# A change to a kernel

A Trainium2 kernel in Tile for eight cores. Each change is traced through the code before it is run; then its result is given, and at the end why.

## The inputs

From the reference program:

~~~python
D_MODEL = 1024
BATCH = 1
SEQ = 512
DEPTH = 2
GROUP_WIDTH = D_MODEL // 4
N_GROUP_HEADS = 4
HEAD_DIM = GROUP_WIDTH // N_GROUP_HEADS
SC_KERNEL = 3
CF_KERNEL = 31
FFN_KERNEL = 3
MOBA_BLOCK = 256
MOBA_TOPK = 3
QUERY_BLOCK = 128
ROPE_THETA = 500000.0
ROPE_DIM = HEAD_DIM // 4
MLA_Q_RANK = 3 * GROUP_WIDTH // 2
MLA_KV_RANK = GROUP_WIDTH // 2
MLA_NOPE_DIM = HEAD_DIM
MLA_ROPE_DIM = HEAD_DIM // 2
MLA_V_DIM = HEAD_DIM
D_FF = ((8 * D_MODEL // 3 + 127) // 128) * 128
EPS = 1e-6
NEG = -1e30
SC_COLS = 3 * GROUP_WIDTH
CF_COLS = 2 * GROUP_WIDTH
MOBA_COLS = 3 * GROUP_WIDTH
MLA_COLS = MLA_Q_RANK + MLA_KV_RANK + MLA_ROPE_DIM
IN_COLS = SC_COLS + CF_COLS + MOBA_COLS + MLA_COLS
SPLITS = (SC_COLS, SC_COLS + CF_COLS, SC_COLS + CF_COLS + MOBA_COLS)
MIX_WIDTH = 4 * GROUP_WIDTH
kernel_name = "hybrid_parallel_conv_moba_mla_block"
_drawn_inputs = setup_float32
def setup_float32(seed: int = 0) -> dict:
    key = jax.random.key(0)
    ks = jax.random.split(key, 20)
    f32 = jnp.float32
    def nrm(k, shape, scale):
        return jax.random.normal(k, shape, f32) * scale
    def gain(k, shape):
        return 1.0 + 0.02 * jax.random.normal(k, shape, f32)
    L = DEPTH
    return {
        "x": jax.random.normal(ks[0], (BATCH, SEQ, D_MODEL), f32),
        "norm_mix_pre": gain(ks[1], (L, D_MODEL)),
        "norm_mix_post": gain(ks[2], (L, D_MODEL)),
        "norm_ffn_pre": gain(ks[3], (L, D_MODEL)),
        "norm_ffn_post": gain(ks[4], (L, D_MODEL)),
        "w_in": nrm(ks[5], (L, D_MODEL, IN_COLS), D_MODEL ** -0.5),
        "conv_a": nrm(ks[6], (L, SC_KERNEL, GROUP_WIDTH), SC_KERNEL ** -0.5),
        "conv_b": nrm(ks[7], (L, CF_KERNEL, GROUP_WIDTH), CF_KERNEL ** -0.5),
        "conv_b_bias": nrm(ks[8], (L, GROUP_WIDTH), 0.01),
        "ln_b_gain": gain(ks[9], (L, GROUP_WIDTH)),
        "ln_b_bias": nrm(ks[10], (L, GROUP_WIDTH), 0.01),
        "mla_q_norm": gain(ks[11], (L, MLA_Q_RANK)),
        "mla_kv_norm": gain(ks[12], (L, MLA_KV_RANK)),
        "w_uq": nrm(ks[13], (L, MLA_Q_RANK, N_GROUP_HEADS * (MLA_NOPE_DIM + MLA_ROPE_DIM)), MLA_Q_RANK ** -0.5),
        "w_ukv": nrm(ks[14], (L, MLA_KV_RANK, N_GROUP_HEADS * (MLA_NOPE_DIM + MLA_V_DIM)), MLA_KV_RANK ** -0.5),
        "w_out": nrm(ks[15], (L, MIX_WIDTH, D_MODEL), MIX_WIDTH ** -0.5),
        "w_ffn_up": nrm(ks[16], (L, D_MODEL, 2 * D_FF), D_MODEL ** -0.5),
        "conv_ffn": nrm(ks[17], (L, FFN_KERNEL, 2 * D_FF), FFN_KERNEL ** -0.5),
        "w_ffn_down": nrm(ks[18], (L, D_FF, D_MODEL), D_FF ** -0.5),
    }
def setup_float32(seed=0):
    import zlib
    import numpy as np
    out = dict(_drawn_inputs(seed))
    spreads = {}
    factors = {'norm_ffn_post': 3.274,
     'conv_b_bias': 4.33,
     'ln_b_gain': 10.462,
     'ln_b_bias': 35.045,
     'mla_q_norm': 8.0,
     'mla_kv_norm': 8.0}
    for name, (base, spread) in spreads.items():
        noise = np.random.default_rng([zlib.crc32(name.encode()), seed]).standard_normal(out[name].shape)
        drawn = base * np.exp(spread * noise) if base else spread * noise
        out[name] = __import__('jax').numpy.asarray(drawn.astype(out[name].dtype))
    for name, factor in factors.items():
        out[name] = (out[name] * factor).astype(out[name].dtype)
    return out
def setup_inputs():
    return {k: jnp.asarray(v).astype(jnp.bfloat16) for k, v in setup_float32(0).items()}
~~~

## The kernel

This version passes the check below. Parts that the changes do not touch are left out, as marked.

~~~python
import numpy as np
import ml_dtypes
from concourse import bass, mybir
BF = mybir.dt.bfloat16
F32 = mybir.dt.float32
F16 = mybir.dt.float16
ALU = mybir.AluOpType
ACT = mybir.ActivationFunctionType
AX = mybir.AxisListType
G8 = [list(range(8))]
ALLX = ("core_a", "core_b", "hbm")
HEADX = ("core_a", "core_b")
D = 1024
S = 512
# ... lines 15 to 28 left out
def _tables():
# ... lines 30 to 45 left out
    own = [rows[:, s, :].reshape(-1) for s in range(2)]
# ... lines 47 to 60 left out
    tm = np.concatenate([np.stack(mt), np.stack(mq2)], axis=2)
    return dict(
        tf=np.ascontiguousarray(tf).astype(np.float16),
        tm=np.ascontiguousarray(tm).astype(ml_dtypes.bfloat16),
    )
def kernel(tc, ins, outs):
    nc = tc.nc
    V, A, P, T = nc.vector, nc.scalar, nc.gpsimd, nc.tensor
    out = outs[0]
    import contextlib
    es = contextlib.ExitStack()
    with es:
        es.enter_context(tc.manual_schedule())
        cst = es.enter_context(tc.sbuf_pool(name="cst", bufs=1))
        wk = es.enter_context(tc.sbuf_pool(name="wk", bufs=1))
        rot2 = es.enter_context(tc.sbuf_pool(name="rot2", bufs=2))
        pmm = es.enter_context(tc.psum_pool(name="pmm", bufs=4))
        psm = es.enter_context(tc.psum_pool(name="psm", bufs=1))
        pac = es.enter_context(tc.psum_pool(name="pac", bufs=1))
        pwm = es.enter_context(tc.psum_pool(name="pwm", bufs=1))
        def mmt(shape=(128, 512), dt=F32, name="mm"):
            return pmm.tile(list(shape), dt, name=name, tag="mm")
# ... lines 83 to 85 left out
                for h in range(2)
            ]
        def smt(shape, dt=F32, name="sm"):
            return psm.tile(list(shape), dt, name=name, tag="sm")
        pidS = nc.sync.partition_id()
# ... lines 91 to 96 stand in the diff
        nc.sync.dma_start(out=xin[:], in_=ins["x"][0, :, :])
        stN = cst.tile([16, 128], BF, name="stN")
        nc.scalar.dma_start(out=stN[:], in_=ins["norm_mix_pre"][:, :].rearrange("l (k p) -> (l k) p", p=128))
        stQ = cst.tile([8, 128], BF, name="stQ")
        nc.scalar.dma_start(out=stQ[0:6, :], in_=ins["mla_q_norm"][:, :].rearrange("l (k p) -> (l k) p", p=128))
        nc.scalar.dma_start(out=stQ[6:8, :], in_=ins["mla_kv_norm"][:, :])
        A.preload_act_table_set("natural_log_exp_and_others")
        ident = cst.tile([128, 128], BF, name="ident")
# ... lines 105 to 110 stand in the diff
        stL = cst.tile([4, 256], BF, name="stL")
        stF = cst.tile([12, 352], BF, name="stF")
        ones = cst.tile([128, 128], BF, name="ones")
        V.memset(ones[:], 1.0)
        nJ = cst.tile([128, 128], BF, name="nJ")
        V.memset(nJ[:], -1.0 / 256)
        cen = cst.tile([128, 128], BF, name="cen")
        V.tensor_tensor(out=cen[:], in0=ident[:], in1=nJ[:], op=ALU.add)
        nid = cst.tile([128, 128], BF, name="nid")
        V.tensor_scalar(nid[:], ident[:], -1.0, None, ALU.mult)
# ... lines 121 to 124 left out
        W = []
        for l in range(L):
            w = {}
            w["T"] = cst.tile([128, 8, 3, 128], BF, name=f"wT{l}")
# ... lines 129 to 134 left out
            W.append(w)
        hS = pidS // 2
        def gate(dst, src):
            P.tensor_copy(dst, src)
        def load_m(l):
# ... lines 140 to 162 stand in the diff
            w = W[l]
            V.tensor_copy(w["M"][:, :, 544:560], w["M"][:, :, 528:544])
            V.tensor_copy(w["M"][:, :, 560:576], w["M"][:, :, 512:528])
        def rot_uq(l):
            w = W[l]
            V.tensor_copy(w["UQ"][:, :, 96:112], w["UQ"][:, :, 80:96])
            V.tensor_copy(w["UQ"][:, :, 112:128], w["UQ"][:, :, 64:80])
        def load_out(l):
            w = W[l]
            wo = ins["w_out"][l, :, :]
# ... lines 173 to 177 left out
        def load_up(l):
            w = W[l]
            wu = ins["w_ffn_up"][l, :, :].rearrange("(k p) n -> p k n", p=128)
            nc.sync.dma_start(out=w["U"][:, :, 0:352], in_=wu[:, :, bass.ds(pidS * 352, 352)])
            nc.sync.dma_start(out=w["U"][:, :, 352:704], in_=wu[:, :, bass.ds(pidS * 352 + 2816, 352)])
        def load_down(l):
            w = W[l]
            wd = ins["w_ffn_down"][l, :, :]
            nc.sync.dma_start(out=w["D"][:, 0:2, :], in_=wd[0:256, :].rearrange("(t p) n -> p t n", p=128))
            nc.sync.dma_start(out=w["D"][0:96, 2, :], in_=wd[256:352, :])
        tabf = cst.tile([128, 1920], F16, name="tabf")
        tabm = cst.tile([128, 320], BF, name="tabm")
        def load_tabf():
            nc.sync.dma_start(out=tabf[64:128, :], in_=dr["tf"][bass.ds(pidS, 1), :, :].rearrange("a p f -> (a p) f"))
        kt = tabf[:, 0:1088]
        cq = tabf[:, 1088:1600]
        mq = tabf[:, 1600:1856]
        mr = tabf[:, 1856:1920]
# ... lines 196 to 208 stand in the diff
            T.transpose(out=xtp[:, k, :], in_=xin[:, 128 * k : 128 * k + 128], identity=ident[0:64, 0:64])
        colsN = cst.tile([128, 16], F32, name="colsN")
        tp = smt([128, 16], BF, name="tpn")
        T.transpose(out=tp[:], in_=stN[:], identity=ident[0:16, 0:16])
        V.tensor_copy(colsN[:], tp[:])
        colsQ = cst.tile([128, 8], F32, name="colsQ")
        identh = cst.tile([128, 128], F16, name="identh")
        colsB = cst.tile([128, 48], F32, name="colsB")
        def gcol(n, l):
            t, o = (colsN, 8 * l) if n == 0 else (colsB, 16 * (n - 1) + 8 * l)
            return t[:, o : o + 8].unsqueeze(2).to_broadcast([128, 8, 64])
        xs = rot2.tile([128, 8, 64], BF, name="xs", tag="xs")
# ... lines 221 to 234 stand in the diff
        colsL = cst.tile([128, 2, 4], F32, name="colsL")
        def prep_colsA():
            tp = smt([128, 8], BF, name="tpq")
            T.transpose(out=tp[:], in_=stQ[:], identity=ident[0:8, 0:8])
            V.tensor_copy(colsQ[:], tp[:])
            tp = smt([64, 70], BF, name="tpa")
            T.transpose(out=tp[:], in_=stA[:], identity=ident[0:70, 0:70])
# ... lines 242 to 247 left out
            V.tensor_copy(identh[:], ident[:])
        def prep_late():
            stL2 = cst.tile([4, 2, 128], BF, name="stL2")
            V.tensor_copy(stL2[:].rearrange("q b (r p) -> q b r p", r=8), stL[:].rearrange("q (r b p) -> q b r p", r=8, b=2))
            tp = smt([128, 2, 4], BF, name="tpl")
            for b in range(2):
                T.transpose(out=tp[:, b, :], in_=stL2[:, b, :], identity=ident[0:4, 0:4])
            V.tensor_copy(colsL[:], tp[:])
            tf = smt([128, 3, 12], BF, name="tpf")
            for t in range(3):
                kt_ = 128 if t < 2 else 96
                T.transpose(out=tf[0:kt_, t, :], in_=stF[:, 128 * t : 128 * t + kt_], identity=ident[0:12, 0:12])
            V.tensor_copy(colsF[:, 0:2, :], tf[:, 0:2, :])
            V.tensor_copy(colsF[0:96, 2, :], tf[0:96, 2, :])
            tp = smt([128, 48], BF, name="tpb")
            T.transpose(out=tp[:], in_=stB[:], identity=ident[0:48, 0:48])
            V.tensor_copy(colsB[:], tp[:])
        Dg = []
        for l in range(L):
            Dg.append(dict(
                ff=cst.tile([128, 9, 128], BF, name=f"dff{l}"),
                ca=cst.tile([32, 3, 32], BF, name=f"dca{l}"),
# ... lines 270 to 274 left out
                E.tensor_scalar(Dg[l]["ca"][:, tap, :], ident[0:32, 0:32], colsA[0:32, 3 * l + tap : 1 + 3 * l + tap], None, ALU.mult)
            for m in range(8):
                E.tensor_scalar(Dg[l]["cb"][:, m, :], id4[:], colsC[:, l, m : m + 1], None, ALU.mult)
        def prep_ff(l, lo, hi, E):
            for i in range(lo, hi):
                half, t = divmod(i, 3)
# ... lines 281 to 288 left out
        vpad = cst.tile([32, 514], F16, name="vpad")
# ... lines 290 to 294 left out
        Vm = cst.tile([128, 4, 128], BF, name="Vm")
        VM = cst.tile([128, 4, 128], BF, name="VM")
# ... lines 297 to 306 left out
        def warm(n, cols=128):
            for _ in range(n):
                T.matmul(out=wsc[:, 0:cols], lhsT=ident[:], rhs=ones[:, 0:cols], start=True, stop=True)
# ... lines 310 to 318 left out
        class RstdX:
            def __init__(s, x):
                s.x = x
                s.sq = rot2.tile([128, 8, 64], BF, name="sq", tag="sq")
            def square(s, h):
                hs = slice(4 * h, 4 * h + 4)
                A.activation(out=s.sq[:, hs, :], in_=s.x[:, hs, :], func=ACT.Square)
            def sum(s):
                s.ps = smt([128, 64])
                colsum(s.sq, range(8), s.ps[:], 8)
            def keep(s):
                s.v = wk.tile([128, 64], F32, name="ssq")
                V.tensor_copy(s.v[:], s.ps[:])
            def rstd(s):
                r = rot2.tile([128, 64], F32, name="r", tag="r")
                rstd_of(r[:], s.ps[:], 1024)
                return r
        def post(x, yps, n, l, nxt):
# ... lines 337 to 341 left out
            if nxt is not None:
                xa = wk.tile([128, 8, 64], F32, name="xa", tag="xgm0" if nxt[0] else "xgf0")
                V.tensor_tensor(out=xa[:], in0=x[:], in1=gcol(*nxt), op=ALU.mult)
            for h in range(2):
                A.activation(out=sq[:, H[h], :], in_=yps[h], func=ACT.Square)
                V.tensor_tensor(out=yg[:, H[h], :], in0=yps[h], in1=gcol(n, l)[:, H[h], :], op=ALU.mult)
            warm(5)
            colsum(sq, range(0, 4), ps[:], 8)
            warm(3)
# ... lines 351 to 354 left out
            xs = rot2.tile([128, 8, 64], F16 if nxt == (0, 1) else BF, name="xs", tag="xs")
# ... lines 356 to 358 left out
            for h in range(2):
                if nxt is not None:
                    V.tensor_tensor(out=yn[:, H[h], :], in0=yg[:, H[h], :], in1=gcol(*nxt)[:, H[h], :], op=ALU.mult)
            for h in range(2):
                V.tensor_tensor(out=yn[:, H[h], :], in0=yn[:, H[h], :], in1=bc(r[:])[:, H[h], :], op=ALU.mult)
                V.tensor_tensor(out=xs[:, H[h], :], in0=xa[:, H[h], :], in1=yn[:, H[h], :], op=ALU.add)
            if nxt is not None:
                for h in range(2):
# ... lines 367 to 375 stand in the diff
                        xg[h][:], xs[:, 4 * h : 4 * h + 4, :].rearrange("p k m -> p (k m)"),
                        remote_sem=cc.sems[h], repeat="R p f -> S p R f")
                r = rfn()
                inc2 = cc.remote_dma_broadcast_einops(rg[:], r[:], remote_sem=cc.sems[2], repeat="R p f -> S p R f")
                for h in range(2):
                    cc.wait_inc(cc.sems[h], inc, acquire=[xg[h][:]])
                cc.wait_inc(cc.sems[2], inc2, acquire=[rg[:]])
            return xg, rg, r
        def xk(xg, k):
            return xg[k // 4][:, :, 64 * (k % 4) : 64 * (k % 4) + 64]
        offs = [0, 256, 448, 576]
        class Attn:
            def __init__(s, qT, kT, Vt, scale, Y2, ob, rc):
                s.qT, s.kT, s.Vt, s.scale, s.Y2, s.ob = qT, kT, Vt, scale, Y2, ob
                s.diag = wk.tile([128, 2, 128], BF, name=f"diag{ob}")
                s.pT = wk.tile([128, 640], BF, name=f"pT{ob}")
                s.rc = rc
            def smax(s, t):
                N = 256 * (t + 1)
                sp = mmt(name="sp")
                T.matmul(out=sp[:, 0:N], lhsT=s.qT[:, 128 * t : 128 * t + 128], rhs=s.kT[:, 0:N], start=True, stop=False)
                T.matmul(out=sp[:, N - 256 : N], lhsT=ident[:], rhs=mskS, start=False, stop=True)
                m = rot2.tile([128, 1], F32, name="mx", tag="mx")
                V.reduce_max(out=m[:], in_=sp[:, 0:N], axis=AX.X)
                A.activation(out=s.diag[:, t, :], in_=nid[:], func=ACT.Copy, scale=m[:])
            def probs(s, gi):
                g = ((0, 1), (2, 3))[gi]
                st = mmt(name="st")
                g0 = offs[g[0]]
                for kb in g:
                    q0 = 64 * kb
                    o0 = offs[kb] - g0
# ... lines 408 to 414 stand in the diff
            def pv(s):
                s.ov = mmt((128, 256), name="ov")
                for kb in range(4):
                    q0 = 64 * kb
                    T.matmul(out=s.ov[:, q0:256], lhsT=s.Vt[:, kb, :], rhs=s.pT[:, offs[kb] : offs[kb] + 256 - q0],
                             start=(kb == 0), stop=(kb == 3))
            def norm(s):
                ob, db = s.ob, 64 - s.ob
                rc = s.rc[ob : ob + 64, :]
                A.activation(out=rc, in_=s.ov[db : db + 64, :], func=ACT.Ln)
                A.activation(out=rc, in_=rc, func=ACT.Exp, scale=-1.0)
# ... lines 426 to 436 stand in the diff
            Ep = {}
            def proj(t, ks):
                if t not in Ep:
                    Ep[t] = mmt()
                for k in ks:
                    T.matmul(out=Ep[t][:].rearrange("p (r m) -> p r m", r=8), lhsT=w["T"][:, k, t, :], rhs=xk(xg, k), start=(k == 0), stop=(k == 7))
            def evict(t):
                e = wk.tile([128, 512], F16, name=f"E{t}")
                V.tensor_tensor(out=e[:], in0=Ep[t][:], in1=rgf, op=ALU.mult)
# ... lines 446 to 453 left out
            def zsum():
                for k in range(3):
                    T.matmul(out=zps[:, 0, :], lhsT=ones[:], rhs=csq[:, k, :], start=(k == 0), stop=(k == 2))
                T.matmul(out=zps[:, 1, :], lhsT=ones[:], rhs=csq[:, 3, :], start=True, stop=True)
# ... lines 458 to 460 left out
            kr = wk.tile([128, 64], F16, name="kr")
            def zgain():
                V.tensor_tensor(out=k1[64:96, :], in0=zm[64:96, 4, :], in1=mr[64:96, :], op=ALU.mult)
                V.tensor_tensor(out=k2[64:96, :], in0=zm[96:128, 4, :], in1=mr[96:128, :], op=ALU.mult)
                V.tensor_tensor(out=zg[:, 0:3, :], in0=zm[:, 0:3, :], in1=colsQ[:, 3 * l : 3 * l + 3].unsqueeze(2).to_broadcast([128, 3, 64]), op=ALU.mult)
                V.tensor_scalar(zg[:, 3, :], zm[:, 3, :], colsQ[:, 6 + l : 7 + l], None, ALU.mult)
            lnq = wk.tile([128, 2, 64], F32, name="lnq")
            rq = wk.tile([128, 2, 64], F32, name="rq")
# ... lines 469 to 479 stand in the diff
                    hs = slice(4 * h, 4 * h + 4)
                    V.tensor_tensor(out=h16[:, hs, :], in0=xgf[:, hs, :], in1=bc(r[:])[:, hs, :], op=ALU.mult)
                rot_in(0)
                prep_colsA()
                prep_conv(0, V)
                warm(10)
                own_down(h16)
                A.activation(out=csq[:], in_=zm[:, 0:4, :], func=ACT.Square)
                warm(6)
# ... lines 489 to 491 left out
                A.activation(out=lnq[:, 0, :], in_=zps[:, 0, :], func=ACT.Ln, scale=1.0 / 384, bias=epsc[:])
                A.activation(out=lnq[:, 1, :], in_=zps[:, 1, :], func=ACT.Ln, scale=1.0 / 128, bias=epsc[:])
            else:
                def rfn():
                    rs.square(0)
                    own_down(xs)
                    A.activation(out=csq[:], in_=zm[:, 0:4, :], func=ACT.Square)
                    rs.square(1)
                    warm(6)
                    zsum()
                    warm(2)
                    rs.sum()
                    zgain()
                    rs.keep()
                    return rs.rstd()
                xg, rg, r = gather_x(xs, rfn, "m", F16)
                rgf = rg[:].rearrange("p r m -> p (r m)")
                proj(1, range(8))
                ms = wk.tile([128, 2, 64], F32, name="ms")
                for i, n in enumerate((384, 128)):
                    V.scalar_tensor_tensor(out=ms[:, i, :], in0=rs.v[:], scalar=n * EPS / 1024, in1=zps[:, i, :], op0=ALU.mult, op1=ALU.add)
# ... lines 513 to 524 left out
            kg = wk.tile([128, 512], F16, name="kg")
            with tc.collective(replica_groups=G8, shared_outs=[mg[:], mkv[:], kg[64:96, :]], sems=1) as cc:
                i1 = cc.remote_dma_broadcast_einops(kg[64:96, :], kr[64:96, :], remote_sem=cc.sems[0], repeat="R p m -> S p (R m)")
                i1 += cc.remote_dma_broadcast_einops(mkv[:], m1[:, 3, :], remote_sem=cc.sems[0], repeat="R p m -> S p (R m)")
                i1 += cc.remote_dma_broadcast_einops(mg[:], m1[:, 0:3, :].rearrange("p k m -> p (k m)"), remote_sem=cc.sems[0], repeat="R p f -> S p R f")
                cc.wait_inc(cc.sems[0], i1, acquire=[mg[:], mkv[:], kg[64:96, :]])
# ... lines 531 to 535 left out
            E2 = evict(1)
# ... lines 537 to 539 left out
            A.activation(out=th[32:64, :], in_=gl[32:64, :], func=ACT.Exp, scale=-1.0)
            A.activation(out=th[32:64, :], in_=th[32:64, :], func=ACT.Ln, bias=1.0)
            A.activation(out=th[32:64, :], in_=th[32:64, :], func=ACT.Exp, scale=-1.0)
            E1 = evict(0)
            rk = mmt(name="rk")
            T.matmul(out=rk[64:128, :], lhsT=kt[64:128, 1024:1088], rhs=E2[64:128, :], start=True, stop=True)
            proj(2, range(8))
            rq_ = mmt(name="rqp")
            T.matmul(out=rq_[64:128, :], lhsT=kt[64:128, 1024:1088], rhs=E1[64:128, :], start=True, stop=True)
            t2 = wk.tile([128, 512], BF, name="t2", tag="t2")
            kT = wk.tile([128, 512], F16, name="kT", tag="kT")
            V.tensor_tensor(out=kT[64:128, :], in0=E2[64:128, :], in1=kt[64:128, 0:512], op=ALU.mult)
            V.tensor_tensor(out=t2[64:128, :], in0=rk[64:128, :], in1=kt[64:128, 512:1024], op=ALU.mult)
            V.tensor_tensor(out=kT[64:128, :], in0=kT[64:128, :], in1=t2[64:128, :], op=ALU.add)
            V.tensor_tensor(out=ush[0:32, 30:542], in0=E1[32:64, :], in1=th[32:64, :], op=ALU.mult)
            for j in range(1, 4):
                if j == 3:
                    V.tensor_copy(ush[32 * j : 32 * j + 32, 30 - j : 542 - j], ush[0:32, 30:542])
                else:
                    A.copy(out=ush[32 * j : 32 * j + 32, 30 - j : 542 - j], in_=ush[0:32, 30:542])
            q2 = wk.tile([128, 256], BF, name="q2")
            qT = wk.tile([128, 256], F16, name="qT")
            V.tensor_tensor(out=own256(qT[64:128, :]), in0=own(E1[64:128, :]), in1=own256(cq[64:128, 0:256]), op=ALU.mult)
            V.tensor_tensor(out=own256(q2[64:128, :]), in0=own(rq_[64:128, :]), in1=own256(cq[64:128, 256:512]), op=ALU.mult)
            V.tensor_tensor(out=qT[64:128, :], in0=qT[64:128, :], in1=q2[64:128, :], op=ALU.add)
            E3 = evict(2)
            qp = mmt(name="qp")
            for j in range(3):
                T.matmul(out=qp[:].rearrange("p (r m) -> p r m", r=8), lhsT=w["UQ"][:, j, :], rhs=mg[:, :, 64 * j : 64 * j + 64], start=(j == 0), stop=(j == 2))
            kp = mmt(name="kp")
            T.matmul(out=kp[0:64, :], lhsT=w["UKV"][:, 0:64], rhs=mkv[:], start=True, stop=True)
            A.copy(out=kg[0:64, :], in_=kp[0:64, :])
# ... lines 572 to 584 stand in the diff
            Y1b = wk.tile([64, 512], F16, name="Y1b")
            A.activation(out=Y1b[32:64, :], in_=cp2[32:64, :], func=ACT.Identity, bias=colsA[32:64, 68 + l : 69 + l])
            y1b = wk.tile([128, 2, 64], F16, name="y1b")
            with tc.collective(replica_groups=G8, shared_outs=[y1b[:]], sems=1) as cc:
                i1 = cc.remote_dma_broadcast_einops(y1b[:], Y1b[32:64, :], remote_sem=cc.sems[0], rearrange="R (a p) (S m) -> S (R p) a m", sizes=dict(a=2))
# ... lines 590 to 634 stand in the diff
            rstd_of(rl[:], lps, 256)
            xz = wk.tile([128, 2, 64], F32, name="xz")
            tl = wk.tile([128, 2, 64], F32, name="tl")
            for a in range(2):
                V.scalar_tensor_tensor(out=xz[:, a, :], in0=xc[:, a, :], scalar=colsL[:, a, l : l + 1], in1=rl[:], op0=ALU.mult, op1=ALU.mult)
# ... lines 640 to 642 left out
            ma.norm()
            A.activation(out=tl[:], in_=tl[:], func=ACT.Exp, scale=-1.0)
            ml.norm()
            y2g = wk.tile([128, 8, 32], F16, name="y2g")
            with tc.collective(replica_groups=G8, shared_outs=[y2g[:]], sems=1) as cc:
                i1 = cc.remote_dma_broadcast_einops(y2g[:], Y2[:], remote_sem=cc.sems[0], rearrange="R p (S i) -> S p R i")
                cc.wait_inc(cc.sems[0], i1, acquire=[y2g[:]])
            A.activation(out=tl[:], in_=tl[:], func=ACT.Ln, bias=1.0)
            A.activation(out=tl[:], in_=tl[:], func=ACT.Exp, scale=-1.0)
            yb = wk.tile([128, 2, 64], F16, name="yb")
            V.tensor_tensor(out=yb[:], in0=xz[:], in1=tl[:], op=ALU.mult)
            yps = acc2("yps")
            def wo(kk, j, rhs):
                T.matmul(out=yps[j // 4][:, j % 4, :], lhsT=w["O"][:, kk, 128 * j : 128 * j + 128], rhs=rhs,
                         start=(kk == 0 and j % 4 == 0), stop=(kk == 7), skip_group_check=True)
            for kk in range(2):
                for j in range(8):
                    wo(kk, j, y1g[:, kk, :])
            warm(16)
# ... lines 662 to 668 left out
        def ffn(x, xs, l):
            w = W[l]
            rs = RstdX(x)
            order = [3, 0, 4, 1, 5, 2]
            ups = {}
            def up_mm(i, ks):
                half, t = divmod(i, 3)
                kt_ = 128 if t < 2 else 96
                if i not in ups:
                    ups[i] = mmt()
                c0 = 352 * half + 128 * t
                for k in ks:
# ... lines 681 to 698 stand in the diff
            act = wk.tile([128, 3, 512], BF, name="act")
            tgs = {}
# ... lines 701 to 707 stand in the diff
                kt_ = 128 if t < 2 else 96
                if half == 0:
                    cp = mmt(name="cps")
                    for tap in range(3):
                        T.matmul(out=cp[0:kt_, :], lhsT=Dg[l]["ff"][0:kt_, 3 * i + tap, 0:kt_], rhs=U[i][0:kt_, tap : tap + 512], start=(tap == 0), stop=(tap == 2))
                    tgs[t] = rot2.tile([128, 512], F16, name="tg", tag="tg")
                    A.activation(out=tgs[t][0:kt_, :], in_=cp[0:kt_, :], func=ACT.Silu)
                    V.tensor_tensor(out=act[0:kt_, t, :], in0=tgs[t][0:kt_, :], in1=cvs[t][0:kt_, :], op=ALU.mult)
                else:
                    cv = rot2.tile([128, 512], F16, name="cv", tag="cv")
                    col = lambda tap: colsF[0:kt_, t, 6 + 3 * l + tap : 7 + 3 * l + tap]
                    V.tensor_scalar(cv[0:kt_, :], U[i][0:kt_, 0:512], col(0), None, ALU.mult)
                    for tap in (1, 2):
                        V.scalar_tensor_tensor(out=cv[0:kt_, :], in0=U[i][0:kt_, tap : tap + 512], scalar=col(tap), in1=cv[0:kt_, :], op0=ALU.mult, op1=ALU.add)
                    cvs[t] = cv
            up(order[0])
            for n in range(1, 6):
                up(order[n])
                conv(order[n - 1])
                if l == 0 and n < 4:
                    prep_ff(1, n - 1, n, A)
            PJ = [[0, 1], [2, 3], [4, 5], [6], [7]]
            pg = [wk.tile([128, 8, len(p), 64], BF, name=f"pg{i}") for i, p in enumerate(PJ)]
            PT = [wk.tile([128, len(p), 512], BF, name=f"PT{i}", tag=f"PT{i % 2}" if i < 3 else ("kT" if i == 3 else "t2")) for i, p in enumerate(PJ)]
            fps = acc2("fps")
            dps = {}
            def down(j, ts):
                if j not in dps:
                    dps[j] = mmt(name="dp")
                for t in ts:
                    kt_ = 128 if t < 2 else 96
                    T.matmul(out=dps[j][:], lhsT=w["D"][0:kt_, t, 128 * j : 128 * j + 128], rhs=act[0:kt_, t, :], start=(t == 0), stop=(t == 2))
            down(0, (0, 1))
            conv(order[5])
# ... lines 742 to 747 stand in the diff
            incs = []
# ... lines 749 to 755 stand in the diff
                            A.copy(out=PT[i][:, jj, :], in_=dps[j][:])
                    incs.append(cc.remote_dma_broadcast_einops(pg[i][:], PT[i][:], remote_sem=cc.sems[i], rearrange="R p j (S m) -> S p R j m"))
                for i in range(len(PJ)):
# ... lines 759 to 770 stand in the diff
        ops = [pac.tile([64, 512], BF, name=f"op{h}", tag=f"ac{h}") for h in range(2)]
        orow = wk.tile([64, 1024], BF, name="orow", tag="xrow")
        for k in range(8):
            T.transpose(out=ops[k // 4][:, 128 * (k % 4) : 128 * (k % 4) + 128], in_=xs[:, k, :], identity=ident[:])
        V.tensor_copy(orow[:, 0:512], ops[0][:])
        A.copy(out=orow[:, 512:1024], in_=ops[1][:])
        ogs = [wk.tile([64, 8, 256], BF, name=f"og{i}", tag=f"xg{'mf'[i // 2]}{i % 2}") for i in range(4)]
        with tc.collective(replica_groups=G8, shared_outs=[o[:] for o in ogs], sems=4) as cc:
            for i in range(4):
                i1 = cc.remote_dma_broadcast_einops(ogs[i][:], orow[:, 256 * i : 256 * i + 256], remote_sem=cc.sems[i], repeat="R p f -> S p R f")
            for i in range(4):
                cc.wait_inc(cc.sems[i], i1, acquire=[ogs[i][:]])
        for i in range(4):
            nc.sync.dma_start(out=out[0, :, 256 * i : 256 * i + 256].rearrange("(r p) c -> p r c", p=64), in_=ogs[i][:])
~~~

## The check

Each version is built for the chip and then run in the instruction-level simulator with its race detector on. The run must end, and the outputs must be finite and agree with the reference within bounds. A version can fail by a data race, a semaphore race, a deadlock, NaN or inf, wrong values, a read of memory that it has not written, or a refusal by the build. The simulator fills memory that was never written with NaN and refuses most reads of bytes that still belong to an earlier tile. Tile gives a tile its slot at its first write; tiles of one tag take their slots in the order in which the code first writes them, while other ready work may be reordered; a deadlock over slots is found when the kernel is built.

## Change 1, to the kernel above

~~~diff
--- before.py
+++ after.py
@@ -91,6 +91,7 @@
         pidG = nc.gpsimd.partition_id()
         pidV = nc.vector.partition_id()
         parV = pidV % 2
+        parA = nc.scalar.partition_id() % 2
         tb = _tables()
         dr = {k: nc.inline_tensor(v, name="tab_" + k) for k, v in tb.items()}
         xin = wk.tile([64, 1024], BF, name="xin", tag="xrow")
@@ -105,6 +106,10 @@
         P.memset(ident[:], 0.0)
         P.affine_select(out=ident[:], in_=ident[:], compare_op=ALU.not_equal, fill=1.0, base=0,
                         pattern=[[-1, 128]], channel_multiplier=1)
+        xg0 = [wk.tile([128, 8, 256], BF, name=f"xgm{h}", tag=f"xgm{h}") for h in range(2)]
+        rg0 = wk.tile([128, 8, 64], F32, name="rgm", tag="rgm")
+        es0 = contextlib.ExitStack()
+        cc0 = es0.enter_context(tc.collective(replica_groups=G8, shared_outs=[xg0[0][:], xg0[1][:], rg0[:]], sems=3))
         stA = cst.tile([70, 64], BF, name="stA")
         V.memset(stA[:], 0.0)
         stB = cst.tile([48, 128], BF, name="stB")
@@ -140,23 +145,20 @@
             w = W[l]
             wi = ins["w_in"][l, :, :].rearrange("(k p) n -> p k n", p=128)
             nc.sync.dma_start(out=w["M"][:, :, 0:544], in_=wi[:, :, 2048:2592])
-        def load_in(l):
-            w = W[l]
+        def load_t(l, t):
             wi = ins["w_in"][l, :, :].rearrange("(k p) n -> p k n", p=128)
-            if l:
-                load_m(l)
-            else:
-                gate(w["T"][0:1, 0, 1, 0:1], xs[0:1, 0, 0:1])
             sp = [
-                (1, 0, 32, 512, 32), (1, 32, 32, 1024, 32), (1, 64, 64, 1536, 64),
-                (0, 0, 32, 0, 32), (0, 32, 32, 768, 32), (0, 64, 64, 1280, 64),
-                (2, 0, 64, 1792, 64), (2, 64, 32, 256, 32),
+                [(0, 32, 0, 32), (32, 32, 768, 32), (64, 64, 1280, 64)],
+                [(0, 32, 512, 32), (32, 32, 1024, 32), (64, 64, 1536, 64)],
+                [(0, 64, 1792, 64), (64, 32, 256, 32)],
             ]
-            for t, c0, n, off, st in sp:
+            for c0, n, off, st in sp[t]:
                 nc.sync.dma_start(
-                    out=w["T"][:, :, t, c0 : c0 + n],
+                    out=W[l]["T"][:, :, t, c0 : c0 + n],
                     in_=wi[:, :, bass.ds((pidS if st == 32 else hS) * st + off, n)],
                 )
+        def load_u(l):
+            w = W[l]
             nc.sync.dma_start(out=w["UQ"][:, :, 0:96], in_=ins["w_uq"][l, :, :].rearrange("(k p) n -> p k n", p=128))
             nc.sync.dma_start(out=w["UKV"][:], in_=ins["w_ukv"][l, :, :])
         def rot_in(l):
@@ -196,13 +198,6 @@
         mskT = tabm[:, 0:64]
         mskS = tabm[:, 64:320]
         load_m(0)
-        load_tabf()
-        nc.gpsimd.dma_start(out=stA[6:68, 0:32], in_=ins["conv_b"][:, :, :].rearrange("l t c -> (l t) c"))
-        nc.gpsimd.dma_start(out=stA[0:6, 0:32], in_=ins["conv_a"][:, :, :].rearrange("l t c -> (l t) c"))
-        nc.gpsimd.dma_start(out=stA[68:70, 32:64], in_=ins["conv_b_bias"][:, :])
-        for n, nm in enumerate(["norm_mix_post", "norm_ffn_pre", "norm_ffn_post"]):
-            nc.gpsimd.dma_start(out=stB[16 * n : 16 * n + 16, :],
-                                in_=ins[nm][:, :].rearrange("l (k p) -> (l k) p", p=128))
         x = rot2.tile([128, 8, 64], F32, name="x", tag="x")
         xtp = pac.tile([128, 8, 64], BF, name="xtp", tag="ac0")
         for k in range(8):
@@ -221,14 +216,19 @@
         for h in range(2):
             hs = slice(4 * h, 4 * h + 4)
             V.tensor_tensor(out=xs[:, hs, :], in0=xtp[:, hs, :], in1=gcol(0, 0)[:, hs, :], op=ALU.mult)
+            inc0 = cc0.remote_dma_broadcast_einops(
+                xg0[h][:], xs[:, hs, :].rearrange("p k m -> p (k m)"), remote_sem=cc0.sems[h], repeat="R p f -> S p R f")
+        gate(W[0]["T"][0:1, 0, 1, 0:1], xs[0:1, 0, 0:1])
+        load_t(0, 1)
+        load_t(0, 0)
+        load_tabf()
+        nc.gpsimd.dma_start(out=stA[6:68, 0:32], in_=ins["conv_b"][:, :, :].rearrange("l t c -> (l t) c"))
+        nc.gpsimd.dma_start(out=stA[0:6, 0:32], in_=ins["conv_a"][:, :, :].rearrange("l t c -> (l t) c"))
+        nc.gpsimd.dma_start(out=stA[68:70, 32:64], in_=ins["conv_b_bias"][:, :])
+        for n, nm in enumerate(["norm_mix_post", "norm_ffn_pre", "norm_ffn_post"]):
+            nc.gpsimd.dma_start(out=stB[16 * n : 16 * n + 16, :],
+                                in_=ins[nm][:, :].rearrange("l (k p) -> (l k) p", p=128))
         V.tensor_copy(x[:], xtp[:])
-        load_in(0)
-        nc.sync.dma_start(out=tabm[:], in_=dr["tm"][bass.ds(pidS, 1), :, :].rearrange("a p f -> (a p) f"))
-        cf = ins["conv_ffn"][:, :, :].rearrange("l t n -> (l t) n")
-        for half in range(2):
-            nc.sync.dma_start(out=stF[6 * half : 6 * half + 6, :], in_=cf[:, bass.ds(pidS * 352 + 2816 * half, 352)])
-        nc.sync.dma_start(out=stL[0:2, :], in_=ins["ln_b_gain"][:, :])
-        nc.sync.dma_start(out=stL[2:4, :], in_=ins["ln_b_bias"][:, :])
         colsA = cst.tile([64, 70], F32, name="colsA")
         colsC = cst.tile([128, 2, 8], F32, name="colsC")
         colsF = cst.tile([128, 3, 12], F32, name="colsF")
@@ -367,9 +367,9 @@
                     V.tensor_tensor(out=yg[:, H[h], :], in0=yg[:, H[h], :], in1=bc(r[:])[:, H[h], :], op=ALU.mult)
                     V.tensor_tensor(out=xn[:, H[h], :], in0=x[:, H[h], :], in1=yg[:, H[h], :], op=ALU.add)
             return xn, xs
-        def gather_x(xs, rfn, nm, dt=BF):
-            xg = [wk.tile([128, 8, 256], dt, name=f"xg{nm}{h}", tag=f"xg{nm}{h}") for h in range(2)]
-            rg = wk.tile([128, 8, 64], F32, name=f"rg{nm}")
+        def gather_x(xs, rfn, nm, dt=BF, xg=None):
+            xg = xg or [wk.tile([128, 8, 256], dt, name=f"xg{nm}{h}", tag=f"xg{nm}{h}") for h in range(2)]
+            rg = wk.tile([128, 8, 64], F32, name=f"rg{nm}", tag=f"rg{nm}")
             with tc.collective(replica_groups=G8, shared_outs=[xg[0][:], xg[1][:], rg[:]], sems=3) as cc:
                 for h in range(2):
                     inc = cc.remote_dma_broadcast_einops(
@@ -408,7 +408,11 @@
                     n = 256 - q0
                     T.matmul(out=st[:, o0 : o0 + n], lhsT=s.kT[:, 128 * kb : 128 * kb + 128], rhs=s.qT[:, q0:256], start=True, stop=False)
                     T.matmul(out=st[:, o0 : o0 + 64], lhsT=ident[:], rhs=mskT, start=False, stop=False)
-                    dd = s.diag[:].rearrange("p a b -> p (a b)")
+                dd = s.diag[:].rearrange("p a b -> p (a b)")
+                for kb in g:
+                    q0 = 64 * kb
+                    o0 = offs[kb] - g0
+                    n = 256 - q0
                     T.matmul(out=st[:, o0 : o0 + n], lhsT=ones[:], rhs=dd[:, q0:256], start=False, stop=True)
                 n = sum(256 - 64 * kb for kb in g)
                 A.activation(out=s.pT[:, g0 : g0 + n], in_=st[:, 0:n], func=ACT.Exp, scale=float(s.scale))
@@ -426,11 +430,13 @@
                 V.tensor_tensor(out=s.Y2[ob : ob + 64, :], in0=s.ov[ob : ob + 64, :], in1=rc, op=ALU.mult)
         def own(ap):
             return ap.rearrange("p (s h i) -> p s h i", s=8, h=2)[:, :, bass.ds(parV, 1), :]
+        def ownA(ap):
+            return ap.rearrange("p (s h i) -> p s h i", s=8, h=2)[:, :, bass.ds(parA, 1), :]
         def own256(ap):
             return ap.rearrange("p (s o i) -> p s o i", s=8, o=1)
         def mixer(x, xs, l):
             w = W[l]
-            rs = RstdX(x)
+            rs = RstdX(x) if l else None
             zm = pac.tile([128, 512], F32, name="zm", tag="ac0")[:, 0:320].rearrange("p (j m) -> p j m", j=5)
             csq = wk.tile([128, 4, 64], BF, name="csq")
             zps = mmt((128, 2, 64), name="zps")
@@ -469,11 +475,7 @@
             if l == 0:
                 xgf = wk.tile([128, 8, 64], F32, name="xgf", tag="yg")
                 V.tensor_tensor(out=xgf[:], in0=x[:], in1=gcol(0, l), op=ALU.mult)
-                rs.square(0)
-                rs.square(1)
-                warm(34)
-                rs.sum()
-                xg, rg, r = gather_x(xs, rs.rstd, "m")
+                xg, rg, r = xg0, rg0, r0
                 rgf = rg[:].rearrange("p r m -> p (r m)")
                 h16 = wk.tile([128, 8, 64], F16, name="h16")
                 for h in range(2):
@@ -572,13 +574,24 @@
             QM = wk.tile([96, 256], F16, name="QM")
             u1 = wk.tile([128, 256], F32, name="u1")
             u2 = wk.tile([128, 256], F32, name="u2")
-            V.tensor_copy(own256(QM[0:64, :]), own(qp[0:64, :]))
+            A.copy(out=own256(QM[0:64, :]), in_=ownA(qp[0:64, :]))
             V.tensor_tensor(out=own256(u1[64:96, :]), in0=own(qp[64:96, :]), in1=own256(mq[64:96, :]), op=ALU.mult)
             V.tensor_tensor(out=own256(u2[64:96, :]), in0=own(qp[96:128, :]), in1=own256(mq[96:128, :]), op=ALU.mult)
             V.tensor_tensor(out=QM[64:96, :], in0=u1[64:96, :], in1=u2[64:96, :], op=ALU.add)
             vp2 = mmt((128, 4, 64), name="vp2")
             for kb in range(4):
                 T.matmul(out=vp2[:, kb, :], lhsT=mkv[:, 128 * kb : 128 * kb + 128], rhs=w["UKV"][:, 64:128], start=True, stop=True)
+            vp = mmt((128, 4, 64), F16, name="vp")
+            for kb in range(4):
+                T.transpose(out=vp[:, kb, :], in_=E3[0:64, 128 * kb : 128 * kb + 128], identity=identh[0:64, 0:64])
+            A.copy(out=VM[:, :, 64:128], in_=vp2[:])
+            A.copy(out=Vm[:, :, 0:64], in_=vp[:])
+            Y2 = wk.tile([128, 256], F16, name="Y2")
+            rc = wk.tile([128, 256], F32, name="rc")
+            ma = Attn(qT[64:128, :], kT[64:128, :], Vm, 64 ** -0.5, Y2, 0, rc)
+            ml = Attn(QM[0:96, :], kg[0:96, :], VM, 96 ** -0.5, Y2, 64, rc)
+            ma.smax(0)
+            ma.smax(1)
             cp2 = mmt(name="cp2")
             for m in range(8):
                 T.matmul(out=cp2[32:64, :], lhsT=Dg[l]["cb"][:, m, :], rhs=ush[:, 4 * m : 4 * m + 512], start=(m == 0), stop=(m == 7))
@@ -590,45 +603,34 @@
                 cc.wait_inc(cc.sems[0], i1, acquire=[y1b[:]])
             gate(w["U"][0:1, 0, 0:1], Y1b[32:33, 0:1])
             load_up(l)
-            vp = mmt((128, 4, 64), F16, name="vp")
-            for kb in range(4):
-                T.transpose(out=vp[:, kb, :], in_=E3[0:64, 128 * kb : 128 * kb + 128], identity=identh[0:64, 0:64])
-            A.copy(out=VM[:, :, 64:128], in_=vp2[:])
-            A.copy(out=Vm[:, :, 0:64], in_=vp[:])
-            Y2 = wk.tile([128, 256], F16, name="Y2")
-            rc = wk.tile([128, 256], F32, name="rc")
-            ma = Attn(qT[64:128, :], kT[64:128, :], Vm, 64 ** -0.5, Y2, 0, rc)
-            ml = Attn(QM[0:96, :], kg[0:96, :], VM, 96 ** -0.5, Y2, 64, rc)
-            ma.smax(0)
-            ma.smax(1)
-            V.tensor_tensor(out=vpad[:, 2:514], in0=E1[0:32, :], in1=E2[0:32, :], op=ALU.mult)
             ml.smax(0)
             ml.smax(1)
-            if l == 0:
-                prep_late()
-            Y1 = wk.tile([32, 512], F16, name="Y1")
-            cp = mmt(name="cp")
-            for tap in range(3):
-                T.matmul(out=cp[64:96, :], lhsT=Dg[l]["ca"][:, tap, :], rhs=vpad[:, tap : tap + 512], start=(tap == 0), stop=(tap == 2))
-            V.tensor_tensor(out=Y1[0:32, :], in0=cp[64:96, :], in1=E3[64:96, :], op=ALU.mult)
-            ma.probs(0)
-            ma.probs(1)
-            ml.probs(0)
-            ml.probs(1)
-            y1g = wk.tile([128, 2, 64], F16, name="y1g")
-            with tc.collective(replica_groups=G8, shared_outs=[y1g[:]], sems=1) as cc:
-                i1 = cc.remote_dma_broadcast_einops(y1g[:], Y1[:], remote_sem=cc.sems[0], rearrange="R (a p) (S m) -> S (R p) a m", sizes=dict(a=2))
-                cc.wait_inc(cc.sems[0], i1, acquire=[y1g[:]])
             xcp = smt([128, 3, 64], name="xcp")
             xc = xcp[:, 0:2, :]
             lps = xcp[:, 2, :]
             for a in range(2):
                 for b in range(2):
                     T.matmul(out=xc[:, a, :], lhsT=(cen if a == b else nJ)[:], rhs=y1b[:, b, :], start=(b == 0), stop=(b == 1))
+            ma.probs(0)
+            ma.probs(1)
             xq = wk.tile([128, 2, 64], BF, name="xq")
             A.activation(out=xq[:], in_=xc, func=ACT.Square)
             for a in range(2):
                 T.matmul(out=lps, lhsT=ones[:], rhs=xq[:, a, :], start=(a == 0), stop=(a == 1))
+            V.tensor_tensor(out=vpad[:, 2:514], in0=E1[0:32, :], in1=E2[0:32, :], op=ALU.mult)
+            if l == 0:
+                prep_late()
+            Y1 = wk.tile([32, 512], F16, name="Y1")
+            ml.probs(0)
+            cp = mmt(name="cp")
+            for tap in range(3):
+                T.matmul(out=cp[64:96, :], lhsT=Dg[l]["ca"][:, tap, :], rhs=vpad[:, tap : tap + 512], start=(tap == 0), stop=(tap == 2))
+            V.tensor_tensor(out=Y1[0:32, :], in0=cp[64:96, :], in1=E3[64:96, :], op=ALU.mult)
+            ml.probs(1)
+            y1g = wk.tile([128, 2, 64], F16, name="y1g")
+            with tc.collective(replica_groups=G8, shared_outs=[y1g[:]], sems=1) as cc:
+                i1 = cc.remote_dma_broadcast_einops(y1g[:], Y1[:], remote_sem=cc.sems[0], rearrange="R (a p) (S m) -> S (R p) a m", sizes=dict(a=2))
+                cc.wait_inc(cc.sems[0], i1, acquire=[y1g[:]])
             ma.pv()
             ml.pv()
             rl = wk.tile([128, 64], F32, name="rl")
@@ -681,18 +683,24 @@
                     T.matmul(out=ups[i][0:kt_, :].rearrange("p (r m) -> p r m", r=8), lhsT=w["U"][:, k, c0 : c0 + kt_], rhs=xk(xg, k), start=(k == 0), stop=(k == 7))
             rs.square(0)
             rs.square(1)
-            warm(20)
-            rs.sum()
+            warm(24)
             def rfn():
+                up_mm(order[0], range(0, 4))
+                rs.sum()
+                up_mm(order[0], range(4, 8))
                 r = rs.rstd()
                 A.preload_act_table_set("silu_and_others")
                 return r
-            xg, rg, r = gather_x(xs, rfn, "f")
+            xg = [wk.tile([128, 8, 256], BF, name=f"xgf{h}", tag=f"xgf{h}") for h in range(2)]
+            xg, rg, r = gather_x(xs, rfn, "f", xg=xg)
             rgf = rg[:].rearrange("p r m -> p (r m)")
             gate(w["D"][0:1, 0, 0:1], xg[0][0:1, 0, 0:1])
             load_down(l)
             if l == 0:
-                load_in(1)
+                load_m(1)
+                for t in (1, 0, 2):
+                    load_t(1, t)
+                load_u(1)
                 load_out(1)
                 prep_conv(1, V)
                 prep_ff(0, 0, 3, A)
@@ -701,7 +709,8 @@
             cvs = {}
             def up(i):
                 kt_ = 128 if i % 3 < 2 else 96
-                up_mm(i, range(8))
+                if i != order[0]:
+                    up_mm(i, range(8))
                 V.tensor_tensor(out=U[i][0:kt_, 2:514], in0=ups[i][0:kt_, :], in1=rgf[0:kt_, :], op=ALU.mult)
             def conv(i):
                 half, t = divmod(i, 3)
@@ -742,6 +751,7 @@
             A.preload_act_table_set("natural_log_exp_and_others")
             down(1, (0, 1))
             down(2, (0, 1))
+            down(3, (0, 1))
             if l == 0:
                 rot_in(1)
                 rot_uq(1)
@@ -749,7 +759,7 @@
             with tc.collective(replica_groups=G8, shared_outs=[p[:] for p in pg], sems=len(PJ)) as cc:
                 for i, p in enumerate(PJ):
                     for jj, j in enumerate(p):
-                        down(j, (2,) if j < 3 else (0, 1, 2))
+                        down(j, (2,) if j < 4 else (0, 1, 2))
                         if j % 2:
                             V.tensor_copy(PT[i][:, jj, :], dps[j][:])
                         else:
@@ -759,12 +769,32 @@
                     cc.wait_inc(cc.sems[i], incs[i], acquire=[pg[i][:]])
             for i, p in enumerate(PJ):
                 h, o = divmod(p[0], 4)
-                if i >= 2:
+                if i in (2, 3):
                     warm(5)
                 for R in range(8):
                     T.matmul(out=fps[h][:, o : o + len(p), :], lhsT=ident[:], rhs=pg[i][:, R, :, :],
                              start=(o == 0 and R == 0), stop=(R == 7), skip_group_check=True)
             return post(x, fps, 3, l, (0, 1) if l == 0 else None)
+        rs0 = RstdX(x)
+        rs0.square(0)
+        rs0.square(1)
+        warm(34)
+        rs0.sum()
+        r0 = rs0.rstd()
+        inc1 = cc0.remote_dma_broadcast_einops(rg0[:], r0[:], remote_sem=cc0.sems[2], repeat="R p f -> S p R f")
+        gate(W[0]["T"][0:1, 0, 2, 0:1], r0[0:1, 0:1])
+        load_t(0, 2)
+        load_u(0)
+        nc.sync.dma_start(out=tabm[:], in_=dr["tm"][bass.ds(pidS, 1), :, :].rearrange("a p f -> (a p) f"))
+        cf = ins["conv_ffn"][:, :, :].rearrange("l t n -> (l t) n")
+        for half in range(2):
+            nc.sync.dma_start(out=stF[6 * half : 6 * half + 6, :], in_=cf[:, bass.ds(pidS * 352 + 2816 * half, 352)])
+        nc.sync.dma_start(out=stL[0:2, :], in_=ins["ln_b_gain"][:, :])
+        nc.sync.dma_start(out=stL[2:4, :], in_=ins["ln_b_bias"][:, :])
+        for h in range(2):
+            cc0.wait_inc(cc0.sems[h], inc0, acquire=[xg0[h][:]])
+        cc0.wait_inc(cc0.sems[2], inc1, acquire=[rg0[:]])
+        es0.close()
         for l in range(L):
             x, xs = mixer(x, xs, l)
             x, xs = ffn(x, xs, l)
~~~

### Trace

1. The hunks, in order.
- `parA`: a second parity register, on ScalarE.
- `xg0`, `rg0`, `cc0`: tags xgm0, xgm1 and rgm, and three semaphores, in a collective held open by `es0`.
- `load_in` is split into `load_t`, `load_u` and a direct `load_m(1)`.
- Prologue: the layer-0 broadcasts go right after `xs`, and the table and staging DMAs are moved.
- `gather_x` takes `xg`; `rg` gets a tag.
- `probs`: the `dd` matmul moves to a second loop over `kb`, in the same PSUM tile `st`.
- `ownA`; `rs` is None at layer 0; `mixer` takes `xg0, rg0, r0`.
- QM copy on ScalarE. `vp`, `ma.smax` go before `cp2`; xcp, probs, vpad and Y1 are reordered (tag mm, 4 slots; tag sm, 1 slot).
- ffn: `rfn` now contains `up_mm` and `rs.sum`; `up` skips `order[0]`.
- `down(3, (0, 1))` is opened early; the warm condition changes.
- Layer-0 statistics, remaining loads and the `cc0` waits come before the layer loop.

2. `parA`/`ownA`. `A.copy(out=own256(QM[0:64, :]), in_=ownA(qp[0:64, :]))` reads PSUM and writes F16 SBUF, which ScalarE may do. The parity value is made on the same engine that uses it. Both sides have 8 × 32 elements per partition. Closed.

3. `load_t`. Old entry (1, 0, 32, 512, 32) becomes `(0, 32, 512, 32)` in `sp[1]`. The three entries of t=0 and the two of t=2 match too. Calls are `load_t(0, 1)`, `load_t(0, 0)`, later `load_t(0, 2)`; layer 1 runs (1, 0, 2). All of `T` is covered, and `load_u` keeps UQ and UKV. Closed.

4. `cc0`. Each half is sent with `remote_sem=cc0.sems[h]`, and the wait on `cc0.sems[h]` uses `inc0`. `inc0` keeps only the last trip's value, but both trips send the same shape, as `gather_x` does with `inc`. `cc0.wait_inc(cc0.sems[2], inc1, acquire=[rg0[:]])` precedes `es0.close()` and the first `mixer`. `r0` is assigned before `mixer` runs. Closed on the printed lines.

5. mm slots around attention. The first writes run qp, kp, vp2, vp, sp, sp, cp2. qp's slot is freed by the QM copy, u1 and u2, kp's by `A.copy(out=kg[0:64, :]...)`, and vp2's by the VM copy. Those readers are all written earlier, so no cycle. `E3` and `identh` exist before `vp`. Closed.

6. `down(3, (0, 1))`. Order of first writes: dp0, the `cps` of `conv(order[5])`, dp1, dp2, dp3. dp3 takes the slot of `cps`, freed by the Silu. dp4 needs a slot of dp0 to dp3, such as dp0's, freed by the copy of j=0 whose `(2,)` matmul comes first. `j < 4` now adds only t=2 for j=3. Closed.

7. `probs(0)`: g=(0,1), g0=0. The first loop at kb=0 has o0=0, n=256: q·k with `start=True, stop=False` on columns 0:256, then the mask on 0:64. kb=1 has o0=256, n=192: `start=True` on columns 256:448. `st` is 128×512 F32, exactly one 2 KiB bank.
Question: does the second start leave kb=0's open group alone? The Trainium skill's PSUM page says a first matmul clears the written-bits of the whole bank in the quadrants it writes, not only its columns. So columns 0:256 lose their bits while their group is still open.
The second loop then runs `rhs=dd[:, q0:256], start=False, stop=True` at kb=0: bits clear, so columns 0:256 are overwritten with −m. The scores and the mask are gone. At kb=1 the bits are set and the add is right. `probs(1)` repeats this for kb=2 (columns 0:128) against kb=3 (128:192). The old code ended each group before the next start.

8. Consequence of step 7. Query columns 0:64 get their probabilities only from kb=0, where every key now has exp(−scale·m). In `ml` both gains are scaled by 8, so nope scores have a spread near 64·8/9.8 = 52 after scaling. Some m·scale will exceed 104, the probabilities and denominators become 0, Ln gives −inf, Exp of its negative gives inf, and 0·inf is NaN in Y2. Elsewhere the values are merely wrong. `skip_group_check=True` on other interleaved matmuls suggests a group check, but where it acts is not visible.

9. ffn's `rfn`. `gather_x` first sends the two halves, then runs `r = rfn()`, then `inc2 = ...`, and only then `cc.wait_inc(cc.sems[h], inc, acquire=[xg[h][:]])`. The new `rfn` runs `up_mm(order[0], range(0, 4))`, whose `rhs=xk(xg, k)` is `xg[0][:, :, 64*k : ...]`, followed by k=4..7 on `xg[1]`.
Question: what orders those TensorE reads after the remote writes of the eight cores? The closure sees the list passed as `xg=xg`, the very tiles that the broadcast fills. The arrival is signalled only by `cc.sems[0]` and `cc.sems[1]`, and their waits stand later than the reads. `warm(24)` before the collective is time, not order, and it precedes the send as well. A local dependency on the send could cover only this core's issue, not the other seven cores' writes into the 512-byte row blocks.
So the first trip k=0 and the last k=7 both read bytes that other cores may write at that moment. In layer 0 those bytes may not have been written at all.

10. Could `up` make this good later? `if i != order[0]: up_mm(i, range(8))` skips a second computation, so `ups[3]` keeps what the early read gave. For `order[1:]` the reads follow the waits and are ordered. The fault does not close.

11. Remaining places. `rs.sum()` inside `rfn` uses the single sm slot; its result is read by `rstd` straight after. The warm condition `i in (2, 3)` touches only `wsc`. `xcp` takes the sm slot before `prep_late`'s tiles; its final readers `rstd_of(rl[:], lps, 256)` and `xz` come after `prep_late`, whose `tp = smt(...)` asks for the same single slot.

12. Following that last item: psm has bufs=1 and `smt` uses tag sm. `xcp` is first written by the xc matmuls; at l=0 `prep_late()` then writes `tpl`, which needs the slot of `xcp`. The release of `xcp` needs `xz`, which reads `xc` on VectorE, written after `prep_late`. Inside `prep_late`, `V.tensor_copy(colsL[:], tp[:])` waits for the transposes, which wait for the slot; `xz` sits behind that copy in VectorE's queue. Under `manual_schedule` that is a cycle: transposes → release of `xcp` → `xz` → the `colsL` copy → transposes. `xz` also reads `colsL` itself as its scalar, so even free reordering keeps the cycle. Before the change `prep_late` preceded `xcp`. This corrects step 11's passing mention: it is a fault.

13. Weighing. Steps 7 and 9 are run-time faults: lost partial sums and an unordered read. Step 12 is certain on every schedule, since `xz` needs `colsL`, `colsL` needs `tpl`, and `tpl` needs the one sm slot held for `xz`. A slot deadlock is found when the kernel is built, before any simulated access. The forecast is a deadlock over tag sm, with the other two behind it.

Verdict before the run: it deadlocks (chance of passing: 2 in 100).

### Result

The version deadlocked.

~~~text
concourse.bass_interp.DeadlockException: Deadlock detected!
Tile tpl_607 (needed by I-608, InstMatmult from kernel.py::254) is waiting for a slot of tag 'sm' of pool 'psm' (bufs=1); all of that tag's slots are held by xcp_579.
If the tiles on a line above must be live at the same time, raise bufs= for their tag or give some of them another tag.
Core 0, ins I-609, InstMatmult from kernel.py::254 deadlocked waiting for instruction I-608, InstMatmult from kernel.py::254 to start in instruction I-609
Core 0, ins I-610, InstTensorCopy from kernel.py::255 deadlocked waiting for instruction I-608, InstMatmult from kernel.py::254 to complete in instruction I-610
Core 0, ins I-610, InstTensorCopy from kernel.py::255 deadlocked waiting for instruction I-609, InstMatmult from kernel.py::254 to complete in instruction I-610
Core 0, ins I-612, InstMatmult from kernel.py::259 deadlocked waiting for instruction I-608, InstMatmult from kernel.py::254 to start in instruction I-612
Core 0, ins I-612, InstMatmult from kernel.py::259 deadlocked waiting for instruction I-609, InstMatmult from kernel.py::254 to start in instruction I-612
Core 0, ins I-613, InstMatmult from kernel.py::259 deadlocked waiting for instruction I-612, InstMatmult from kernel.py::259 to start in instruction I-613
Core 0, ins I-614, InstMatmult from kernel.py::259 deadlocked waiting for instruction I-613, InstMatmult from kernel.py::259 to start in instruction I-614
Core 0, ins I-614, InstMatmult from kernel.py::259 deadlocked waiting for instruction I-608, InstMatmult from concourse/kernel
~~~

## Trying a fix

Step 12 found it: `tpl_607`, needed by I-608, awaits tag `sm` (bufs=1), held by `xcp_579`; the cut list names the copy I-610 behind it. `prep_late()` must precede `xcp`. Steps 7 and 9 hold: `dd` must close each group; the `xg` waits must precede `rfn()`.

~~~diff
--- before.py
+++ after.py
@@ -376,8 +376,8 @@
                         xg[h][:], xs[:, 4 * h : 4 * h + 4, :].rearrange("p k m -> p (k m)"),
                         remote_sem=cc.sems[h], repeat="R p f -> S p R f")
+                for h in range(2):
+                    cc.wait_inc(cc.sems[h], inc, acquire=[xg[h][:]])
                 r = rfn()
                 inc2 = cc.remote_dma_broadcast_einops(rg[:], r[:], remote_sem=cc.sems[2], repeat="R p f -> S p R f")
-                for h in range(2):
-                    cc.wait_inc(cc.sems[h], inc, acquire=[xg[h][:]])
                 cc.wait_inc(cc.sems[2], inc2, acquire=[rg[:]])
             return xg, rg, r
@@ -409,9 +409,5 @@
                     T.matmul(out=st[:, o0 : o0 + n], lhsT=s.kT[:, 128 * kb : 128 * kb + 128], rhs=s.qT[:, q0:256], start=True, stop=False)
                     T.matmul(out=st[:, o0 : o0 + 64], lhsT=ident[:], rhs=mskT, start=False, stop=False)
-                dd = s.diag[:].rearrange("p a b -> p (a b)")
-                for kb in g:
-                    q0 = 64 * kb
-                    o0 = offs[kb] - g0
-                    n = 256 - q0
+                    dd = s.diag[:].rearrange("p a b -> p (a b)")
                     T.matmul(out=st[:, o0 : o0 + n], lhsT=ones[:], rhs=dd[:, q0:256], start=False, stop=True)
                 n = sum(256 - 64 * kb for kb in g)
@@ -606,4 +602,6 @@
             ml.smax(0)
             ml.smax(1)
+            if l == 0:
+                prep_late()
             xcp = smt([128, 3, 64], name="xcp")
             xc = xcp[:, 0:2, :]
@@ -619,6 +617,4 @@
                 T.matmul(out=lps, lhsT=ones[:], rhs=xq[:, a, :], start=(a == 0), stop=(a == 1))
             V.tensor_tensor(out=vpad[:, 2:514], in0=E1[0:32, :], in1=E2[0:32, :], op=ALU.mult)
-            if l == 0:
-                prep_late()
             Y1 = wk.tile([32, 512], F16, name="Y1")
             ml.probs(0)
~~~

The three `prep_late` tiles now come and go before `xcp` takes the one sm slot. Each `st` group closes before the next start. The early `up_mm` reads wait for their halves, which every core sends before `rfn()`, so no cycle between cores arises. The new risk is a read of a shared output inside its open collective, or a hidden fault in the long-open `cc0` or in left-out lines. A pass is likelier than not. Chance of passing: 77 in 100.

The patched version passed the check.

The run confirms the patched version in the simulator; it was not run on a chip. The patch cures the fault: no `sm` tile waits for its own reader's input any more. The hunks for `probs` and `gather_x` were not tested alone, so the run by itself proves neither needed. The `probs` hunk gives up the later place of the `dd` matmul, so kb=1's scores again queue behind kb=0's `dd`. Another place to mend that is a single `start=True` per `st` bank, with `skip_group_check=True` on its matmuls as in `wo`.

## Why change 1 failed

The deciding rule comes from Tile's slot rule, which the message bears out: a tile gets its slot at its first write, and one slot serves one live tile. The holder here could not be released, because `xz`, a reader of `xc`, also takes `colsL`, which `prep_late()` produces. In the kernel before the change `prep_late()` stood ahead of `xcp`, and that order protected these lines.

On a chip. The build stops while the instructions are being ordered, so no program exists and nothing reaches a chip.

The trace in hindsight. Step 12 decided it. Step 3 says that all of `T` is covered; for t=2 the two entries load only columns 0:96, as before the change, and the verdict does not turn on it. Step 9 holds: `wait_inc` executes nothing by itself here, and this core's reads written before it do not wait for the count, so the reads inside `rfn` were unordered. The patched version puts the waits for `xg` ahead of `rfn()`. The build stopped before this fault could show. Step 7's lost partial sums agree with the Trainium skill's PSUM page, and the patched version closes each group before the next start; neither fault was run by itself. Step 8's size estimate is not run.

To carry over. When a call that allocates from a one-slot tag moves past another tile of that tag, check whether any access of the holder needs, directly or through other instructions, what the call produces. The same holds for a tag with more slots once all of them are held.
